# A change to a kernel

A Trainium2 kernel in Tile. Each change is traced through the code before it is run; then its result is given, and at the end why.

## The inputs

From the reference program:

~~~python
D_MODEL = 1024
BATCH = 1
SEQ = 2048
DEPTH = 1
CHUNK = 64
N_META = 16
Q_BLOCK = 128
D_MIX = D_MODEL
D_POOL = D_MIX // 2
POOL_WINDOWS = (2, 4, 8, 16)
N_POOL_GROUPS = len(POOL_WINDOWS)
POOL_GROUP = D_POOL // N_POOL_GROUPS
N_HEADS = 4
QK_NOPE = 128
QK_ROPE = 64
V_HEAD = 128
D_ATTN = N_HEADS * V_HEAD
Q_LORA = 256
KV_LORA = 128
ROPE_THETA = 10000.0
EPS = 1e-6
SPLIT_POINTS = (D_POOL, 2 * D_POOL, 2 * D_POOL + Q_LORA,
                2 * D_POOL + Q_LORA + KV_LORA,
                2 * D_POOL + Q_LORA + KV_LORA + QK_ROPE)
D_IN = 2 * D_POOL + Q_LORA + KV_LORA + QK_ROPE + D_ATTN
kernel_name = "hymba_pool_mla_hybrid"
_drawn_inputs = setup_inputs
def setup_inputs(seed: int = 0) -> dict:
    key = jax.random.key(seed)
    ks = jax.random.split(key, 16)
    f32 = jnp.float32
    def nrm(k, shape, scale):
        return jax.random.normal(k, shape, f32) * scale
    return {
        "x": nrm(ks[0], (BATCH, SEQ, D_MODEL), 1.0),
        "meta_tokens": nrm(ks[1], (N_META, D_MODEL), 1.0),
        "norm_g": 1.0 + nrm(ks[2], (DEPTH, D_MODEL), 0.02),
        "w_in": nrm(ks[3], (DEPTH, D_MODEL, D_IN), D_MODEL ** -0.5),
        "q_norm_g": 1.0 + nrm(ks[4], (DEPTH, Q_LORA), 0.02),
        "w_q_b": nrm(ks[5], (DEPTH, Q_LORA, N_HEADS * (QK_NOPE + QK_ROPE)), Q_LORA ** -0.5),
        "kv_norm_g": 1.0 + nrm(ks[6], (DEPTH, KV_LORA), 0.02),
        "w_kv_b": nrm(ks[7], (DEPTH, KV_LORA, N_HEADS * (QK_NOPE + V_HEAD)), KV_LORA ** -0.5),
        "pool_w": nrm(ks[8], (DEPTH, N_POOL_GROUPS, POOL_GROUP, POOL_GROUP), POOL_GROUP ** -0.5),
        "pool_scale": 1.0 + nrm(ks[9], (DEPTH, D_POOL), 0.02),
        "w_out": nrm(ks[10], (DEPTH, D_MIX, D_MODEL), D_MIX ** -0.5),
        "final_norm_g": 1.0 + nrm(ks[11], (D_MODEL,), 0.02),
    }
def setup_inputs(seed=0):
    import zlib
    import numpy as np
    out = dict(_drawn_inputs(seed))
    spreads = {}
    factors = {'meta_tokens': 5.875,
     'norm_g': 5.569,
     'q_norm_g': 8.0,
     'kv_norm_g': 8.0,
     'pool_scale': 8.0,
     'final_norm_g': 2.827}
    for name, (base, spread) in spreads.items():
        noise = np.random.default_rng([zlib.crc32(name.encode()), seed]).standard_normal(out[name].shape)
        drawn = base * np.exp(spread * noise) if base else spread * noise
        out[name] = __import__('jax').numpy.asarray(drawn.astype(out[name].dtype))
    for name, factor in factors.items():
        out[name] = (out[name] * factor).astype(out[name].dtype)
    return out
~~~

## The kernel

This version passes the check below.

~~~python
from contextlib import ExitStack
import numpy as np
import concourse.bass as bass
import concourse.tile as tile
from concourse import mybir
from concourse.masks import make_identity
F32 = mybir.dt.float32
F32R = mybir.dt.float32r
F16 = mybir.dt.float16
AF = mybir.ActivationFunctionType
ALU = mybir.AluOpType
AX = mybir.AxisListType
P = 128
D = 1024
SEQ = 2048
META = 16
L = SEQ + META
H = 4
CH = 64
NCH = SEQ // CH
KT = D // P
NJ = (L + P - 1) // P
G = 256
NG = SEQ // G
EPS = 1e-6
ALPHA = float(192.0 ** -0.5)
WINDOWS = (2, 4, 8, 16)
SP = float(2.0 ** 14)
SV = float(2.0 ** 8)
UNSCALE = float(2.0 ** -23)
KLO = 1024
A_ROWS = (0, 1, 1, 1, 1, 1, 1, 1, 1, 1, 1, 1, 1)
A_BUFS = (2, 2, 4)
A_LAG = (2, 0)
B1_BUFS = (2, 2, 4)
B1_LAG = (3, 1)
B2_BUFS = (2, 2, 4)
B2_LAG = (3, 1)
NS = 6
HL_PIECE = 512
QB = "m"
HOIST = 2
XAT = 1
WDVE = (10, 0, 0)
STRICT = 0
WPIECE = 256
ORDER = (5, 6, 7, 4)
QG0 = 14
QP = 3
QP2 = 15
C1W = 2
C1_AT = 12
def f(ap):
    return ap.bitcast(F32)
def hymba(tc, hT, hcat, tab, w_tok, w_m, w_out, wqT, wqr, wkT, wv, pool_w,
          gains, gkv, gfin, out):
    nc = tc.nc
    es = ExitStack()
    PSUM = bass.MemoryType.PSUM
    def open_pool(name, bufs=1, side=None, space=None):
        kw = dict(name=name, bufs=bufs)
        if not space:
            kw["reuse_waits"] = "tile"
        if side:
            kw["side"] = side
        if space:
            kw["space"] = space
        cm = tc.tile_pool(**kw)
        return cm, cm.__enter__()
    def close_pool(cm):
        cm.__exit__(None, None, None)
    ps_cm, psp = open_pool("psp", space=PSUM)
    def bank(tag, name):
        return psp.tile([P, 512], F32, name=name, tag=tag, bufs=NS if tag == "s" else 8 - NS)
    dr_cm, drp = open_pool("drp", space=bass.MemoryType.DRAM)
    const_cm, cp = open_pool("const", side="left")
    ident = cp.tile([P, P], F32, name="ident")
    make_identity(nc, ident)
    expo = cp.tile([P, 2], F32, name="expo")
    nc.gpsimd.memset(expo, -0.5)
    inv2 = cp.tile([P, 2], F32, name="inv2")
    nc.gpsimd.memset(inv2[:, 0:1], 1.0 / 256.0)
    nc.gpsimd.memset(inv2[:, 1:2], 1.0 / 128.0)
    gains_t = cp.tile([P, KT + 2 + 1 + H], F32, name="gains_t")
    nc.scalar.dma_start(out=gains_t, in_=gains)
    gin_t, gq_t, gkv_t, psc_t = gains_t[:, 0:8], gains_t[:, 8:10], gains_t[:, 10:11], gains_t[:, 11:15]
    warm = cp.tile([P, 1], F32, name="warm")
    nc.scalar.activation(out=warm, in_=expo[:, 0:1], func=AF.Exp)
    psh_t = cp.tile([P, H], F32, name="psh_t")
    nc.vector.tensor_scalar(out=psh_t, in0=psc_t, scalar1=0.5, scalar2=None, op0=ALU.mult)
    rall = cp.tile([P, 18], F32, name="rall")
    nc.gpsimd.memset(rall, 1.0)
    ca_cm, cap = open_pool("ca", side="left")
    kv_cm, kv = open_pool("kv", side="left")
    klo = kv.tile([P, 2, 2, KLO + META], F32R, name="klo")
    kx_cm, kx = open_pool("kx", side="right")
    khi = kx.tile([P, 2, 2, L - KLO], F32R, name="khi", tag="khi", bufs=1, padded_shape=[P, 2, 2, 1088])
    vh = kv.tile([P, NJ, P], F16, name="vh")
    vl = kv.tile([P, NJ, P], F16, name="vl")
    nc.gpsimd.memset(vh[:, NJ - 1, :], 0.0)
    nc.gpsimd.memset(vl[:, NJ - 1, :], 0.0)
    weh = kv.tile([P, 2, H, P], F32R, name="weh")
    wel = kv.tile([P, 2, H, P], F32R, name="wel")
    wrh = kv.tile([P, 2, G], F32R, name="wrh")
    wrl = kv.tile([P, 2, G], F32R, name="wrl")
    wvh = kv.tile([P, H, P], F32R, name="wvh")
    wvl = kv.tile([P, H, P], F32R, name="wvl")
    gqa = kv.tile([P, 2], F32, name="gqa")
    gks = kv.tile([P, 1], F32, name="gks")
    q_cm, qp = open_pool("qp", side="left")
    a_cm, ap = open_pool("ph0", side="right")
    s_cm, at = open_pool("attA", side="right")
    xb = {}
    def load_tile(j, parts=1):
        c0 = j * P
        T = min(P, L - c0)
        raw = ap.tile([P, KT, P], F32, name=f"raw{j}", tag="raw", bufs=2)
        xb[j] = (T, raw)
        kk = KT // parts
        for k in range(0, KT, kk):
            nc.sync.dma_start(out=raw[:, k:k + kk, :T], in_=hT[:, k:k + kk, c0:c0 + T])
            yield
    def load_rest(j):
        c0 = j * P
        T, raw = xb[j]
        xt = ap.tile([P, D], F32, name=f"xt{j}", tag="xt", bufs=2)
        nc.sync.dma_start(out=xt[:T], in_=hcat[c0:c0 + T, :])
        tb = ap.tile([P, 2, 64], F32, name=f"tb{j}", tag="tb", bufs=3)
        nc.sync.dma_start(out=tb[:T], in_=tab[c0:c0 + T].rearrange("t (a b) -> t a b", a=2))
        xb[j] = (T, raw, xt, tb)
    wth = ap.tile([P, KT, 448], F32R, name="wth")
    wtl = ap.tile([P, KT, 448], F32R, name="wtl")
    first = [load_tile(0, 4), load_tile(1, 4)]
    for k in range(0, KT, 2):
        wpool, wtag, wbufs = ((ap, "xt", 2), (qp, "oh", 1), (ap, "xt", 2), (qp, "ol", 1))[k // 2]
        wraw = wpool.tile([P, 2, 448], F32, name=f"wraw{k}", tag=wtag, bufs=wbufs, padded_shape=[P, 2, 512])
        if k == 0:
            nc.sync.dma_start(out=wraw[:, 0], in_=w_tok[:, 0])
            for x in first:
                next(x)
            nc.sync.dma_start(out=wraw[:, 1], in_=w_tok[:, 1])
        else:
            nc.sync.dma_start(out=wraw, in_=w_tok[:, k:k + 2])
            for x in first:
                next(x)
        for e in range(2):
            nc.scalar.mul(out=wth[:, k + e], in_=wraw[:, e], mul=gin_t[:, k + e:k + e + 1])
            nc.vector.scalar_tensor_tensor(out=wtl[:, k + e], in0=wraw[:, e], scalar=gin_t[:, k + e:k + e + 1],
                                           in1=f(wth[:, k + e]), op0=ALU.mult, op1=ALU.subtract)
    load_rest(0)
    load_rest(1)
    cq = {}
    def cq_parts(t0, n):
        parts = []
        t = max(t0, META)
        while t < t0 + n:
            r = t - META
            s = r // 512
            e = min(t0 + n, META + (s + 1) * 512)
            if s not in cq:
                cq[s] = cap.tile([P, 2, 512], F32, name=f"cq{s}", tag="ca", bufs=5)
            parts.append((s, r - s * 512, t - t0, e - t))
            t = e
        return parts
    p0 = {}
    def phase0(js):
        for j in js:
            p0[j] = (ap.tile([P, KT, P], F32R, name=f"xh{j}", tag="xh", bufs=2),
                     ap.tile([P, KT, P], F32R, name=f"xl{j}", tag="xl", bufs=2),
                     bank("s", f"tok{j}"))
        kk = 8 // len(js) // len(js)
        for k in range(0, KT, kk):
            for j in js:
                T, raw = xb[j][:2]
                xh, xl, ps = p0[j]
                nc.scalar.copy(out=xh[:, k:k + kk, :T], in_=raw[:, k:k + kk, :T])
                nc.vector.tensor_sub(out=xl[:, k:k + kk, :T], in0=raw[:, k:k + kk, :T], in1=f(xh[:, k:k + kk, :T]))
        for k in range(KT):
            for j in js:
                T = xb[j][0]
                xh, xl, ps = p0[j]
                for i, (a, w) in enumerate(((xh, wth), (xh, wtl), (xl, wth))):
                    nc.tensor.matmul(ps[:T, :448], lhsT=a[:, k, :T], rhs=w[:, k], start=k + i == 0, stop=k == KT - 1 and i == 2)
    def post0(j):
        T, raw, xt, tb = xb.pop(j)
        ps = p0.pop(j)[2]
        r = rall[:T, j:j + 1]
        ss = ap.tile([P, 1], F32, name=f"ss{j}", tag="ss", bufs=3)
        nc.scalar.activation(out=xt[:T], in_=xt[:T], func=AF.Square, accum_out=ss[:T])
        nc.gpsimd.tensor_scalar(out=ss[:T], in0=ss[:T], scalar1=1.0 / D, scalar2=EPS, op0=ALU.mult, op1=ALU.add)
        nc.gpsimd.tensor_tensor(out=r, in0=ss[:T], in1=expo[:T, 0:1], op=ALU.pow)
        s2 = ap.tile([P, 256], F32, name=f"s2{j}", tag="s2", bufs=1)
        st = ap.tile([P, 2], F32, name=f"st{j}", tag="st", bufs=3)
        nc.scalar.activation(out=s2[:T], in_=ps[:T, 0:256], func=AF.Square, scale=r, accum_out=st[:T, 0:1])
        nc.scalar.activation(out=s2[:T, :P], in_=ps[:T, 256:384], func=AF.Square, scale=r, accum_out=st[:T, 1:2])
        nc.gpsimd.tensor_tensor(out=st[:T], in0=st[:T], in1=inv2[:T], op=ALU.mult)
        nc.gpsimd.tensor_scalar(out=st[:T], in0=st[:T], scalar1=EPS, scalar2=None, op0=ALU.add)
        nc.gpsimd.tensor_tensor(out=st[:T], in0=st[:T], in1=expo[:T], op=ALU.pow)
        nc.gpsimd.tensor_scalar(out=st[:T], in0=st[:T], scalar1=r, scalar2=1.0, op0=ALU.mult, op1=ALU.mult)
        u = ap.tile([P, 512], F32, name=f"u{j}", tag="u", bufs=2)
        ra = ap.tile([P, 2, 64], F32, name=f"ra{j}", tag="ra", bufs=2)
        kr = ps[:T, 384:448]
        nc.vector.scalar_tensor_tensor(out=ra[:T, 0], in0=kr, scalar=r, in1=tb[:T, 0], op0=ALU.mult, op1=ALU.mult)
        nc.vector.scalar_tensor_tensor(out=ra[:T, 1, 0:32], in0=ps[:T, 416:448], scalar=r, in1=tb[:T, 1, 0:32], op0=ALU.mult, op1=ALU.mult)
        nc.vector.scalar_tensor_tensor(out=ra[:T, 1, 32:64], in0=ps[:T, 384:416], scalar=r, in1=tb[:T, 1, 32:64], op0=ALU.mult, op1=ALU.mult)
        nc.gpsimd.tensor_tensor(out=u[:T, 384:512].rearrange("p (a b) -> p a b", a=2),
                                in0=ra[:T, 0:1].broadcast_to([T, 2, 64]), in1=ra[:T, 1:2].broadcast_to([T, 2, 64]), op=ALU.add)
        nc.vector.tensor_scalar(out=u[:T, 0:256], in0=ps[:T, 0:256], scalar1=st[:T, 0:1], scalar2=None, op0=ALU.mult)
        nc.vector.tensor_scalar(out=u[:T, 256:384], in0=ps[:T, 256:384], scalar1=st[:T, 1:2], scalar2=None, op0=ALU.mult)
        nc.scalar.mul(out=vh[:T, j], in_=u[:T, 256:384], mul=SV)
        nc.vector.scalar_tensor_tensor(out=vl[:T, j], in0=u[:T, 256:384], scalar=SV, in1=vh[:T, j], op0=ALU.mult, op1=ALU.subtract)
        pt = bank("s", f"pt{j}").rearrange("p (a b) -> p a b", a=4)
        for a in range(4):
            nc.tensor.transpose(out=pt[:, a, :T], in_=u[:T, a * P:(a + 1) * P], identity=ident[:T, :T])
        c0 = j * P
        for (s, r0, o2, n2) in cq_parts(c0, T):
            nc.vector.tensor_copy(out=cq[s][:, :, r0:r0 + n2], in_=pt[:, 0:2, o2:o2 + n2])
        for t, b0, b1 in ((klo, 0, KLO + META), (khi, KLO, L)):
            lo, hi = max(c0, b0), min(c0 + T, b1)
            if lo < hi:
                dst, src = t[:, :, :, lo - b0:hi - b0], pt[:, 2:4, lo - c0:hi - c0]
                nc.scalar.copy(out=dst[:, 0], in_=src)
                nc.vector.tensor_sub(out=dst[:, 1], in0=src, in1=f(dst[:, 0]))
    def prep_attention():
        gk_bc = ap.tile([P, P], F32, name="gk_bc", tag="u", bufs=2, padded_shape=[P, 512])
        nc.scalar.dma_start(out=gk_bc, in_=gkv.partition_broadcast(P))
        wk_r = ap.tile([P, H, P], F32, name="wk_r", tag="u", bufs=2)
        nc.scalar.dma_start(out=wk_r, in_=wkT.rearrange("p (h c) -> p h c", h=H))
        wq_r = ap.tile([P, H, 256], F32, name="wq_r", tag="xt", bufs=2)
        nc.scalar.dma_start(out=wq_r, in_=wqT.rearrange("p (h i) -> p h i", h=H))
        wr_r = ap.tile([P, 2, 256], F32, name="wr_r", tag="raw", bufs=2, padded_shape=[P, 2, 512])
        nc.scalar.dma_start(out=wr_r, in_=wqr)
        wv_r = ap.tile([P, H, P], F32, name="wv_r", tag="raw", bufs=2, padded_shape=[P, KT, P])
        nc.scalar.dma_start(out=wv_r, in_=wv.rearrange("p (h d) -> p h d", h=H))
        nc.vector.tensor_scalar(out=gqa, in0=gq_t, scalar1=ALPHA, scalar2=None, op0=ALU.mult)
        nc.vector.tensor_scalar(out=gks, in0=gkv_t, scalar1=UNSCALE, scalar2=None, op0=ALU.mult)
        nc.vector.tensor_tensor(out=wk_r, in0=wk_r, in1=gk_bc.rearrange("p (o c) -> p o c", o=1).broadcast_to([P, H, P]), op=ALU.mult)
        for i in range(2):
            pw = bank("m", f"we{i}").rearrange("p (h c) -> p h c", h=H)
            for h in range(H):
                nc.tensor.matmul(pw[:, h], lhsT=wq_r[:, h, i * P:(i + 1) * P], rhs=wk_r[:, h], start=True, stop=True)
            nc.scalar.mul(out=weh[:, i], in_=pw, mul=gqa[:, i:i + 1])
            nc.vector.scalar_tensor_tensor(out=wel[:, i], in0=pw, scalar=gqa[:, i:i + 1], in1=f(weh[:, i]), op0=ALU.mult, op1=ALU.subtract)
            nc.scalar.mul(out=wrh[:, i], in_=wr_r[:, i], mul=gqa[:, i:i + 1])
            nc.vector.scalar_tensor_tensor(out=wrl[:, i], in0=wr_r[:, i], scalar=gqa[:, i:i + 1], in1=f(wrh[:, i]), op0=ALU.mult, op1=ALU.subtract)
        nc.scalar.mul(out=wvh, in_=wv_r, mul=gks[:, 0:1])
        nc.vector.scalar_tensor_tensor(out=wvl, in0=wv_r, scalar=gks[:, 0:1], in1=f(wvh), op0=ALU.mult, op1=ALU.subtract)
    qs = {}
    def qprep(g):
        c, o = cq[g // 2], (g % 2) * G
        ch = qp.tile([P, 2, G], F32R, name=f"ch{g}", tag="ch", bufs=1)
        cl = qp.tile([P, 2, G], F32R, name=f"cl{g}", tag="cl", bufs=1)
        nc.scalar.copy(out=ch, in_=c[:, :, o:o + G])
        nc.vector.tensor_sub(out=cl, in0=c[:, :, o:o + G], in1=f(ch))
        qh = qp.tile([P, 4, H, CH], F32R, name=f"qh{g}", tag="qh", bufs=2)
        ql = qp.tile([P, 4, H, CH], F32R, name=f"ql{g}", tag="ql", bufs=2)
        qr = qp.tile([P, 4, H, CH], F32R, name=f"qr{g}", tag="qr", bufs=2)
        for hp in range(2):
            ps = bank(QB, f"qa{g}_{hp}").rearrange("p (h c t) -> p h c t", h=2, c=4)
            for h2 in range(2):
                h = 2 * hp + h2
                i = 0
                for k in range(2):
                    for (w, x) in ((weh, ch), (wel, ch), (weh, cl)):
                        nc.tensor.matmul(ps[:, h2].rearrange("p c t -> p (c t)"), lhsT=w[:, k, h], rhs=x[:, k], start=i == 0, stop=i == 5)
                        i += 1
            dst = qh[:, :, 2 * hp:2 * hp + 2].rearrange("p c h t -> p h c t")
            nc.scalar.copy(out=dst, in_=ps)
            nc.vector.tensor_sub(out=ql[:, :, 2 * hp:2 * hp + 2].rearrange("p c h t -> p h c t"), in0=ps, in1=f(dst))
        tb = qp.tile([P, 2, 2, 64], F32, name=f"qtb{g}", tag="qtb", bufs=2)
        nc.sync.dma_start(out=tb, in_=tab[META + g * G:META + (g + 1) * G].rearrange("(s t) (a b) -> t s a b", s=2, a=2))
        ps = bank(QB, f"qp{g}")
        for s in range(2):
            i = 0
            for k in range(2):
                for (x, w) in ((ch, wrh), (ch, wrl), (cl, wrh)):
                    nc.tensor.matmul(ps[:, s * 256:(s + 1) * 256], lhsT=x[:, k, s * P:(s + 1) * P], rhs=w[:, k], start=i == 0, stop=i == 5)
                    i += 1
        p5 = ps.rearrange("p (s h d) -> p s h d", s=2, h=H)
        ra = qp.tile([P, 2, H, 64], F32, name=f"qra{g}", tag="ch", bufs=1)
        rb = qp.tile([P, 2, H, 64], F32, name=f"qrb{g}", tag="cl", bufs=1)
        for s in range(2):
            p4, cos, sin = p5[:, s], tb[:, s, 0:1], tb[:, s, 1:2]
            nc.vector.tensor_tensor(out=ra[:, s], in0=p4, in1=cos.broadcast_to([P, H, 64]), op=ALU.mult)
            nc.vector.tensor_tensor(out=rb[:, s, :, 0:32], in0=p4[:, :, 32:64], in1=sin[:, :, 0:32].broadcast_to([P, H, 32]), op=ALU.mult)
            nc.vector.tensor_tensor(out=rb[:, s, :, 32:64], in0=p4[:, :, 0:32], in1=sin[:, :, 32:64].broadcast_to([P, H, 32]), op=ALU.mult)
            nc.gpsimd.tensor_tensor(out=ra[:, s], in0=ra[:, s], in1=rb[:, s], op=ALU.add)
        pt = bank(QB, f"qt{g}").rearrange("p (s j c t) -> p s j c t", s=2, j=2, c=2)
        for s in range(2):
            for j in range(2):
                nc.tensor.transpose(out=pt[:, s, j].rearrange("p c t -> p (c t)"), in_=ra[:, s, 2 * j:2 * j + 2].rearrange("p a b -> p (a b)"), identity=ident)
        for s in range(2):
            for e in range(2):
                dst = qr[:, 2 * s:2 * s + 2, e::2].rearrange("p c h t -> p h c t")
                src = pt[e * 64:(e + 1) * 64, s]
                nc.scalar.copy(out=dst[0:64], in_=src)
                nc.vector.tensor_sub(out=dst[64:128], in0=src, in1=f(dst[0:64]))
        qs[g] = (qh, ql, qr)
    pts = {}
    seen = []
    lastq = [None]
    def scores(c, p, pool, bufs):
        qh, ql, qr = qs[c // 4]
        cc = c % 4
        n = META + CH * (c + 1)
        npad = (n + P - 1) // P * P
        nmax = META + CH * (bufs[0] + 1)
        ntm = (nmax + P - 1) // P
        blocks = []
        for t, b0, b1 in ((klo, 0, n),) if n <= KLO + META else ((klo, 0, KLO), (khi, KLO, n)):
            m = b1 - b0
            nb = (m + 511) // 512
            per = (m // 16 + nb - 1) // nb * 16
            blocks += [(o + b0, min(per, m - o), t, o) for o in range(0, m, per)]
        nb = len(blocks)
        st = qp.tile([P, 16], F32, name=f"st{c}_{p}", tag="st", bufs=6)
        mx, sm = st[:, 0:nb], st[:, 5:5 + nb]
        nm, tot, rs, ri = st[:, 10:11], st[:, 11:12], st[:, 12:13], st[:, 13:14]
        def q(t, rows=P):
            return t[:rows, cc, 2 * p:2 * p + 2].rearrange("p h t -> p (h t)")
        pss = []
        for bi, (o, w, kt, ko) in enumerate(blocks):
            ps = bank("s", f"s{c}_{p}_{bi}")
            sl = slice(ko, ko + w)
            nc.tensor.matmul(ps[:, :w], lhsT=q(qh), rhs=kt[:, 0, 0, sl], start=True, stop=False)
            nc.tensor.matmul(ps[:, :w], lhsT=q(qh), rhs=kt[:, 1, 0, sl], start=False, stop=False)
            nc.tensor.matmul(ps[:, :w], lhsT=q(ql), rhs=kt[:, 0, 0, sl], start=False, stop=False)
            nc.tensor.matmul(ps[:, :w], lhsT=q(qr), rhs=kt[:, 0, 1, sl], start=False, stop=False)
            lastq[0] = nc.tensor.matmul(ps[:, :w], lhsT=q(qr, 64), rhs=kt[:64, 1, 1, sl], start=False, stop=True)
            if nb > 1:
                nc.vector.reduce_max(out=mx[:, bi:bi + 1], in_=ps[:, :w], axis=AX.X)
            else:
                nc.vector.reduce_max(out=nm, in_=ps[:, :w], axis=AX.X, negate=True)
            pss.append(ps)
        if nb > 1:
            nc.vector.reduce_max(out=nm, in_=mx, axis=AX.X, negate=True)
        def get_pt():
            return pool.tile([P, 2 * npad // P, P], F16, name=f"pt{c}_{p}", tag="pt", bufs=bufs[3], padded_shape=[P, 2 * ntm, P])
        def get_hl():
            return pool.tile([P, 2 * npad], F16, name=f"hl{c}_{p}", tag="hl", bufs=bufs[2], padded_shape=[P, 2 * ntm * P])
        pre = None
        if pool not in seen:
            seen.append(pool)
            pre = (get_pt(), get_hl())
        pr = pool.tile([P, n], F32, name=f"p{c}_{p}", tag="p", bufs=bufs[1], padded_shape=[P, nmax])
        for bi, (o, w, _, _) in enumerate(blocks):
            nc.scalar.activation(out=pr[:, o:o + w], in_=pss[bi][:, :w], func=AF.Exp, bias=nm, accum_out=sm[:, bi:bi + 1])
        if nb > 1:
            nc.vector.reduce_sum(out=tot, in_=sm, axis=AX.X)
        else:
            tot = sm
        nc.vector.reciprocal(out=ri, in_=tot)
        nc.vector.tensor_scalar(out=rs, in0=ri, scalar1=SP, scalar2=None, op0=ALU.mult)
        def finish():
            hf = pre[1] if pre else get_hl()
            hl = hf.rearrange("p (a n) -> p a n", a=2)
            if npad > n:
                nc.gpsimd.memset(hl[:, :, n:], 0.0)
            np_ = max(1, round(n / HL_PIECE))
            step_ = (n // 16 + np_ - 1) // np_ * 16
            for o in range(0, n, step_):
                e = min(n, o + step_)
                nc.gpsimd.tensor_scalar(out=hl[:, 0, o:e], in0=pr[:, o:e], scalar1=ri, scalar2=SP, op0=ALU.mult, op1=ALU.mult)
                nc.vector.scalar_tensor_tensor(out=hl[:, 1, o:e], in0=pr[:, o:e], scalar=rs, in1=hl[:, 0, o:e], op0=ALU.mult, op1=ALU.subtract)
            pt = pre[0] if pre else get_pt()
            nc.sync.dma_start_transpose(out=pt, in_=hf)
            pts[(c, p)] = (pt, npad // P)
        return finish
    og = {}
    attn = {}
    def pv(c, p):
        g = c // 4
        if g not in og:
            og[g] = [qp.tile([P, H, 4, CH], F32R, name=f"oh{g}", tag="oh", bufs=1),
                     qp.tile([P, H, 4, CH], F32R, name=f"ol{g}", tag="ol", bufs=1), 0]
        oh, ol, _ = og[g]
        ps = bank("m", f"o{c}_{p}")
        pt, nt = pts.pop((c, p))
        i = 0
        for t in range(nt):
            for (v, a) in ((vh, 0), (vh, nt), (vl, 0)):
                nc.tensor.matmul(ps[:, :P], lhsT=v[:, t], rhs=pt[:, a + t], start=i == 0, stop=i == 3 * nt - 1)
                i += 1
        src = ps[:, :P].rearrange("p (h t) -> p h t", h=2)
        hs = slice(2 * p, 2 * p + 2)
        nc.scalar.copy(out=oh[:, hs, c % 4], in_=src)
        nc.vector.tensor_sub(out=ol[:, hs, c % 4], in0=src, in1=f(oh[:, hs, c % 4]))
        og[g][2] += 1
        if og[g][2] == 8:
            vproj(g)
    cab = []
    def vproj(g):
        oh, ol, _ = og.pop(g)
        pool = cab[0] if g >= 5 else cap
        t = pool.tile([P, H, G], F32, name=f"at{g}", tag="ca", bufs=3 if g >= 5 else 5)
        for hp in range(2):
            ps = bank("m", f"av{g}_{hp}")
            for h2 in range(2):
                h = 2 * hp + h2
                for i, (w, x) in enumerate(((wvh, oh), (wvl, oh), (wvh, ol))):
                    nc.tensor.matmul(ps[:, h2 * G:(h2 + 1) * G], lhsT=w[:, h], rhs=x[:, h].rearrange("p c t -> p (c t)"), start=i == 0, stop=i == 2)
            nc.scalar.copy(out=t[:, 2 * hp:2 * hp + 2].rearrange("p h t -> p (h t)"), in_=ps)
        attn[g] = t
    pend = []
    fin = []
    def step(c, p, pool, bufs, lag, delay):
        fin.append(scores(c, p, pool, bufs))
        while len(fin) > delay:
            fin.pop(0)()
        pend.append((c, p))
        while len(pend) > lag:
            if STRICT:
                with tc.issue_after(lastq[0].ins):
                    pv(*pend.pop(0))
            else:
                pv(*pend.pop(0))
    def flush():
        while fin:
            fin.pop(0)()
        while pend:
            pv(*pend.pop(0))
    SUBS = [(0, 272)] + [(272 + 256 * i, 256) for i in range(7)]
    MORDER = (0, 4, 1, 5, 2, 6, 3, 7, 8, 9, 10, 11)
    PASSES = ((0,), (1, 2, 3), (4, 5, 6, 7))
    cpools = []
    cnt = {"x": 0, "wr": 0, "wh": 0, "wl": 0}
    xs, wts, mixg, rbcs = {}, {}, {}, {}
    def wtile(tag, cols, dt, name):
        n = cnt[tag]
        cnt[tag] += 1
        pool = cpools[0 if len(cpools) == 1 or n % 4 < 2 else 1]
        return pool.tile([P, cols], dt, name=name, tag=tag, bufs=2, padded_shape=[P, 1088 if tag == "wr" else D])
    def xtile(name):
        n = cnt["x"]
        cnt["x"] += 1
        if n % 4 == 0:
            t = kx.tile([P, 2, 2176], F32R, name=name, tag="khi", bufs=1)[:, :, :2048 + (128 if n == 0 else 0)]
        else:
            t = cpools[1].tile([P, 2, 2048], F32R, name=name, tag=f"y{n % 4}", bufs=1)
        return t[:, 0], t[:, 1]
    def load_x(i):
        o, n = SUBS[i]
        h_, l_ = xtile(f"y{i}")
        xh = h_[:, :KT * n].rearrange("p (k t) -> p k t", k=KT)
        xl = l_[:, :KT * n].rearrange("p (k t) -> p k t", k=KT)
        for k0 in (0, 4):
            raw = wtile("wr", 4 * n, F32, f"yr{i}_{k0}").rearrange("p (k t) -> p k t", k=4)
            nc.sync.dma_start(out=raw, in_=hT[:, k0:k0 + 4, o:o + n])
            for k in range(k0, k0 + 4):
                nc.scalar.mul(out=xh[:, k], in_=raw[:, k - k0], mul=gin_t[:, k:k + 1])
                nc.vector.scalar_tensor_tensor(out=xl[:, k], in0=raw[:, k - k0], scalar=gin_t[:, k:k + 1], in1=f(xh[:, k]),
                                               op0=ALU.mult, op1=ALU.subtract)
        xs[i] = (xh, xl)
        pool, b = (cpools[0], 1) if i == 0 else (cpools[1], 4)
        rbcs[i] = pool.tile([P, n], F32, name=f"rbc{i}", tag="rbc", bufs=b)
        nc.scalar.dma_start(out=rbcs[i], in_=rd[o:o + n].partition_broadcast(P))
    def load_w(ps_, m):
        wr = wtile("wr", D, F32, f"wr{ps_}_{m}")
        nc.sync.dma_start(out=wr, in_=w_m[m])
        wh = wtile("wh", D, F32R, f"wh{ps_}_{m}")
        wl = wtile("wl", D, F32R, f"wl{ps_}_{m}")
        for n, o in enumerate(range(0, D, WPIECE)):
            sl = slice(o, o + WPIECE)
            nc.scalar.copy(out=wh[:, sl], in_=wr[:, sl])
            eng = nc.vector if WDVE[ps_] >> n & 1 else nc.gpsimd
            eng.tensor_tensor(out=wl[:, sl], in0=wr[:, sl], in1=f(wh[:, sl]), op=ALU.subtract)
        wts[(ps_, m)] = (wh.rearrange("p (k c) -> p k c", k=KT), wl.rearrange("p (k c) -> p k c", k=KT))
    def mproj(ps_, m, i):
        o, n = SUBS[i]
        sk = n - G if m >= 4 else 0
        wh, wl = wts[(ps_, m)]
        xh, xl = xs[i]
        ps = bank("s", f"mp{i}_{m}")
        e = 0
        for k in range(KT):
            for (a, x) in ((wh, xh), (wl, xh), (wh, xl)):
                nc.tensor.matmul(ps[:, :n - sk], lhsT=a[:, k], rhs=x[:, k, sk:n], start=e == 0, stop=e == 3 * KT - 1)
                e += 1
        return ps
    def pool_in(g, i, ps):
        n = SUBS[i][1]
        c1, carry = cw["pool"], cw["carry"]
        u = c1.tile([P, 16 + n], F32, name=f"u{i}_{g}", tag="u", bufs=2, padded_shape=[P, 288])
        nc.gpsimd.tensor_copy(out=u[:, 0:16], in_=carry[:, g])
        nc.vector.tensor_tensor(out=u[:, 16:16 + n], in0=ps[:, :n], in1=rbcs[i], op=ALU.mult)
        nc.gpsimd.tensor_copy(out=carry[:, g], in_=u[:, n:n + 16])
        src, lo, stp = u, 0, 1
        for q in range(g + 1):
            lo += stp
            dst = c1.tile([P, 16 + n], F32, name=f"w{i}_{g}_{q}", tag="win", bufs=2, padded_shape=[P, 288])
            nc.vector.tensor_add(out=dst[:, lo:16 + n], in0=src[:, lo:16 + n], in1=src[:, lo - stp:16 + n - stp])
            src = dst
            stp *= 2
        t0 = 16 + n - G
        pl = c1.tile([P, G], F32, name=f"pl{i}_{g}", tag="th", bufs=2)
        nc.vector.scalar_tensor_tensor(out=pl, in0=src[:, t0:16 + n], scalar=1.0 / WINDOWS[g], in1=u[:, t0:16 + n],
                                       op0=ALU.mult, op1=ALU.subtract)
        plh = c1.tile([P, G], F32R, name=f"plh{i}_{g}", tag="plh", bufs=2)
        pll = c1.tile([P, G], F32R, name=f"pll{i}_{g}", tag="pll", bufs=1)
        nc.scalar.copy(out=plh, in_=pl)
        nc.vector.tensor_sub(out=pll, in0=pl, in1=f(plh))
        return plh, pll
    def gate(m, i, ps):
        n = SUBS[i][1]
        gt = cw["pool"].tile([P, G], F32, name=f"gt{i}_{m}", tag="gt", bufs=3)
        th = cw["pool"].tile([P, G], F32, name=f"th{i}_{m}", tag="th", bufs=2)
        nc.vector.tensor_tensor(out=gt, in0=ps[:, :G], in1=rbcs[i][:, n - G:n], op=ALU.mult)
        nc.scalar.activation(out=th, in_=gt, func=AF.Tanh, scale=0.5)
        nc.vector.scalar_tensor_tensor(out=gt, in0=th, scalar=1.0, in1=gt, op0=ALU.add, op1=ALU.mult)
        return gt
    def pool_out(g, i, plh, pll, gt):
        pwh, pwl = cw["pw"]
        ps = bank("m", f"pm{i}_{g}")
        for e, (w, x) in enumerate(((pwh, plh), (pwl, plh), (pwh, pll))):
            nc.tensor.matmul(ps[:, :G], lhsT=w[:, g], rhs=x, start=e == 0, stop=e == 2)
        nc.vector.scalar_tensor_tensor(out=mixg[i][:, g], in0=ps[:, :G], scalar=psh_t[:, g:g + 1],
                                       in1=gt, op0=ALU.mult, op1=ALU.mult)
    cw = {}
    def pre_c(pool):
        cpools.append(pool)
        cw["pool"] = pool
        cw["carry"] = pool.tile([P, H, 16], F32, name="carry")
        nc.gpsimd.memset(cw["carry"], 0.0)
        mixg[0] = pool.tile([P, H, G], F32, name="mix0")
        load_x(0)
        load_w(0, MORDER[0])
        load_w(0, MORDER[1])
        pw_r = wtile("wr", H * P, F32, "pw_r")
        nc.sync.dma_start(out=pw_r, in_=pool_w)
        pwh = pool.tile([P, H, P], F32R, name="pwh")
        pwl = pool.tile([P, H, P], F32R, name="pwl")
        pw4 = pw_r.rearrange("p (g d) -> p g d", g=H)
        nc.scalar.copy(out=pwh, in_=pw4)
        nc.vector.tensor_sub(out=pwl, in0=pw4, in1=f(pwh))
        cw["pw"] = (pwh, pwl)
    wos = {}
    def load_wo(kp):
        woh, wol = (t.rearrange("p (k n) -> p k n", k=2) for t in xtile(f"wo{kp}"))
        for e in range(2):
            k = 2 * kp + e
            wr = wtile("wr", D, F32, f"wor{k}")
            nc.sync.dma_start(out=wr, in_=w_out[:, k])
            nc.scalar.copy(out=woh[:, e], in_=wr)
            nc.vector.tensor_sub(out=wol[:, e], in0=wr, in1=f(woh[:, e]))
            wos[k] = (woh[:, e], wol[:, e])
    delayed = []
    def run_pass(ps_):
        subs = PASSES[ps_]
        for pi in range(0, len(MORDER), 2):
            m0, m1 = MORDER[pi], MORDER[pi + 1]
            for n, i in enumerate(subs):
                if i not in xs:
                    load_x(i)
                for m in (m0, m1):
                    if (ps_, m) not in wts:
                        load_w(ps_, m)
                if n == len(subs) // 2 and pi + 2 < len(MORDER):
                    load_w(ps_, MORDER[pi + 2])
                    load_w(ps_, MORDER[pi + 3])
                q0 = mproj(ps_, m0, i)
                if m0 < 4:
                    pls = pool_in(m0, i, q0)
                else:
                    g0 = gate(m0, i, q0)
                g1 = gate(m1, i, mproj(ps_, m1, i))
                while delayed:
                    pool_out(*delayed.pop())
                if m0 < 4:
                    delayed.append((m0, i, *pls, g1))
                else:
                    t = attn[i]
                    for m, gt in ((m0, g0), (m1, g1)):
                        nc.gpsimd.tensor_tensor(out=t[:, m - 8], in0=t[:, m - 8], in1=gt, op=ALU.mult)
                if ps_ == 0 and XAT <= pi // 2 < XAT + 3:
                    load_x(1 + pi // 2 - XAT)
                if ps_ == 0 and pi == len(MORDER) - 2:
                    load_w(1, MORDER[0])
                    load_w(1, MORDER[1])
                if pi == len(MORDER) - 2:
                    if ps_ == 2:
                        load_wo(n)
                    elif ps_ == 1:
                        if n == 0:
                            load_x(4)
                            load_w(2, MORDER[0])
                            load_w(2, MORDER[1])
                        load_x(5 + n)
            del wts[(ps_, m0)], wts[(ps_, m1)]
    rows = [(c, p) for c in range(8) for p in range(2)]
    per_tile = {j: v for j, v in zip(range(4, 17), A_ROWS)}
    phase0((0, 1))
    for j in range(2, NJ):
        for _ in load_tile(j):
            pass
        phase0((j,))
        post0(j - 2)
        load_rest(j)
        if j == 2:
            prep_attention()
        if j == QG0:
            qprep(ORDER[0])
        if j == NJ - 1:
            post0(j - 1)
            post0(j)
        if j == 4:
            qprep(0)
        if j == 7:
            qprep(1)
        for _ in range(per_tile.get(j, 0)):
            step(*rows.pop(0), at, (7,) + A_BUFS, *A_LAG)
    while rows:
        step(*rows.pop(0), at, (7,) + A_BUFS, *A_LAG)
    pr0 = tc.cur_priority
    flush()
    rt = ap.tile([18, P], F32, name="rt", tag="u", bufs=2, padded_shape=[18, 512])
    prt = bank("m", "prt")
    nc.tensor.transpose(out=prt[:18, :P], in_=rall, identity=ident)
    nc.scalar.copy(out=rt, in_=prt[:18, :P])
    rd = drp.tile([18 * P], F32, name="rd")
    nc.scalar.dma_start(out=rd.rearrange("(a b) -> a b", b=P), in_=rt)
    close_pool(s_cm)
    close_pool(a_cm)
    cb_cm, cbp = open_pool("cab", side="right")
    cab.append(cbp)
    s_cm, at = open_pool("attB", side="right")
    order = ORDER
    for gi, g in enumerate(order):
        for c in range(4 * g + 3, 4 * g - 1, -1):
            if c % 4 == QP:
                qprep(order[gi + 1] if gi + 1 < 4 else 3)
            for p in range(2):
                if gi == 0 and c % 4 == 3 and p < HOIST:
                    with tc.high_priority(offset=tc.cur_priority - pr0):
                        step(c, p, at, (NCH - 1,) + B1_BUFS, *B1_LAG)
                else:
                    step(c, p, at, (NCH - 1,) + B1_BUFS, *B1_LAG)
    if QP2 == 15:
        qprep(2)
    for p in range(2):
        step(15, p, at, (NCH - 1,) + B1_BUFS, *B1_LAG)
    flush()
    close_pool(s_cm)
    c1_cm, c1 = open_pool("c1", side="right")
    s_cm, at = open_pool("attC", side="right")
    for c in range(14, 7, -1):
        if c == QP2:
            qprep(2)
        for p in range(2):
            step(c, p, at, (14,) + B2_BUFS, *B2_LAG)
        if c == C1_AT:
            pre_c(c1)
    flush()
    close_pool(s_cm)
    close_pool(q_cm)
    close_pool(kv_cm)
    mx_cm, mxp = open_pool("mixp", side="left")
    for i in range(1, NG):
        mixg[i] = mxp.tile([P, H, G], F32, name=f"mix{i}")
    gf = mxp.tile([P, D], F32, name="gf")
    c2_cm, c2 = open_pool("c2", side="right")
    cpools.append(c2)
    run_pass(0)
    run_pass(1)
    run_pass(2)
    nc.scalar.dma_start(out=gf, in_=gfin.partition_broadcast(P))
    for t in range(SEQ // P):
        xr = wtile("wr", D, F32, f"xr{t}")
        nc.sync.dma_start(out=xr, in_=hcat[META + t * P:META + (t + 1) * P, :])
        mh = wtile("wh", D, F32R, f"mh{t}").rearrange("p (k t) -> p k t", k=KT)
        ml = wtile("wl", D, F32R, f"ml{t}").rearrange("p (k t) -> p k t", k=KT)
        a = attn[t // 2][:, :, (t % 2) * P:(t % 2 + 1) * P]
        m = mixg[t // 2][:, :, (t % 2) * P:(t % 2 + 1) * P]
        nc.scalar.copy(out=mh[:, 0:4], in_=m)
        nc.scalar.copy(out=mh[:, 4:8], in_=a)
        nc.gpsimd.tensor_tensor(out=ml[:, 0:4], in0=m, in1=f(mh[:, 0:4]), op=ALU.subtract)
        nc.vector.tensor_sub(out=ml[:, 4:8], in0=a, in1=f(mh[:, 4:8]))
        ss = c2.tile([P, 4], F32, name=f"oss{t}", tag="oss", bufs=3)
        for hf in range(2):
            ps = bank("s", f"op{t}_{hf}")
            sl = slice(hf * 512, hf * 512 + 512)
            i = 0
            for k in range(KT):
                wh, wl = wos[k]
                for (x, w) in ((mh, wh), (mh, wl), (ml, wh)):
                    nc.tensor.matmul(ps, lhsT=x[:, k], rhs=w[:, sl], start=i == 0, stop=i == 3 * KT - 1)
                    i += 1
            nc.vector.tensor_add(out=xr[:, sl], in0=ps, in1=xr[:, sl])
            sq = mxp.tile([P, 512], F32, name=f"osq{t}_{hf}", tag="osq", bufs=1)
            nc.scalar.activation(out=sq, in_=xr[:, sl], func=AF.Square, accum_out=ss[:, hf:hf + 1])
        nc.gpsimd.tensor_tensor(out=ss[:, 2:3], in0=ss[:, 0:1], in1=ss[:, 1:2], op=ALU.add)
        nc.gpsimd.tensor_scalar(out=ss[:, 2:3], in0=ss[:, 2:3], scalar1=1.0 / D, scalar2=EPS, op0=ALU.mult, op1=ALU.add)
        nc.gpsimd.tensor_tensor(out=ss[:, 3:4], in0=ss[:, 2:3], in1=expo[:, 0:1], op=ALU.pow)
        nc.vector.scalar_tensor_tensor(out=xr, in0=xr, scalar=ss[:, 3:4], in1=gf, op0=ALU.mult, op1=ALU.mult)
        nc.sync.dma_start(out=out[t * P:(t + 1) * P, :], in_=xr)
    close_pool(c2_cm)
    close_pool(c1_cm)
    close_pool(cb_cm)
    close_pool(kx_cm)
    close_pool(mx_cm)
    close_pool(ca_cm)
    close_pool(const_cm)
    close_pool(dr_cm)
    close_pool(ps_cm)
def rope_constants():
    a = np.arange(32, dtype=np.float32) / np.float32(32)
    inv = np.float32(1.0) / (10000.0 ** a.astype(np.float64)).astype(np.float32)
    ang = (np.arange(L, dtype=np.float32)[:, None] * inv[None, :]).astype(np.float64)
    c, s = np.cos(ang).astype(np.float32), np.sin(ang).astype(np.float32)
    return np.ascontiguousarray(np.concatenate([c, c, -s, s], axis=1))
def layout(x, meta_tokens, norm_g, w_in, q_norm_g, w_q_b, kv_norm_g, w_kv_b,
           pool_w, pool_scale, w_out, final_norm_g):
    A = lambda v: np.ascontiguousarray(np.asarray(v))
    x, meta_tokens = A(x), A(meta_tokens)
    hcat = A(np.concatenate([meta_tokens, x[0]], axis=0))
    w_in = A(w_in)[0]
    wq = A(w_q_b)[0].reshape(256, H, 192)
    wkv = A(w_kv_b)[0].reshape(128, H, 256)
    wm = np.concatenate([w_in[:, :1024], w_in[:, 1472:1984]], axis=1)
    return {
        "hT": A(hcat.T.reshape(KT, P, L).transpose(1, 0, 2)),
        "hcat": hcat,
        "tab": rope_constants(),
        "w_tok": A(w_in[:, 1024:1472].reshape(KT, P, 448).transpose(1, 0, 2)),
        "w_m": A(wm.reshape(KT, P, 12, P).transpose(2, 1, 0, 3).reshape(12, P, D)),
        "w_out": A(A(w_out)[0].reshape(KT, P, D).transpose(1, 0, 2)),
        "wqT": A(wq[:, :, :128].transpose(2, 1, 0).reshape(P, H * 256)),
        "wqr": A(wq[:, :, 128:].reshape(2, P, 256).transpose(1, 0, 2)),
        "wkT": A(wkv[:, :, :128].transpose(2, 1, 0).reshape(P, H * P)),
        "wv": A(wkv[:, :, 128:].reshape(P, H * P)),
        "pool_w": A(A(pool_w)[0].transpose(1, 0, 2).reshape(P, H * P)),
        "gains": A(np.concatenate([A(norm_g)[0].reshape(KT, P).T, A(q_norm_g)[0].reshape(2, P).T,
                                   A(kv_norm_g)[0].reshape(1, P).T, A(pool_scale)[0].reshape(H, P).T], axis=1)),
        "gkv": A(A(kv_norm_g)[0]),
        "gfin": A(final_norm_g),
    }
def kernel(x, meta_tokens, norm_g, w_in, q_norm_g, w_q_b, kv_norm_g, w_kv_b,
           pool_w, pool_scale, w_out, final_norm_g):
    import concourse.bacc as bacc
    from concourse.bass_utils import run_bass_kernel_spmd
    arrays = layout(x, meta_tokens, norm_g, w_in, q_norm_g, w_q_b, kv_norm_g, w_kv_b,
                    pool_w, pool_scale, w_out, final_norm_g)
    nc = bacc.Bacc("TRN2", target_bir_lowering=False, num_devices=1)
    args = [nc.dram_tensor(f"{k}_in", v.shape, mybir.dt.from_np(v.dtype), kind="ExternalInput").ap()
            for k, v in arrays.items()]
    out = nc.dram_tensor("out_dram", (SEQ, D), F32, kind="ExternalOutput").ap()
    with tile.TileContext(nc, schedule_with_timeline_sim=True) as tc:
        hymba(tc, *args, out)
    r = run_bass_kernel_spmd(nc, [{f"{k}_in": v for k, v in arrays.items()}], core_ids=[0])
    return r.results[0]["out_dram"].reshape(1, SEQ, D)
~~~

## The check

Each version is built for the chip and then run in the instruction-level simulator with its race detector on. The run must end, and the outputs must be finite and agree with the reference within bounds. A version can fail by a data race, a semaphore race, a deadlock, NaN or inf, wrong values, a read of memory that it has not written, or a refusal by the build. The simulator fills memory that was never written with NaN and refuses most reads of bytes that still belong to an earlier tile. Tile gives a tile its slot at its first write; tiles of one tag take their slots in the order in which the code first writes them, while other ready work may be reordered; a deadlock over slots is found when the kernel is built.

## Change 1, to the kernel above

~~~diff
--- before.py
+++ after.py
@@ -25,9 +25,10 @@
 EPS = 1e-6
 ALPHA = float(192.0 ** -0.5)
 WINDOWS = (2, 4, 8, 16)
-SP = float(2.0 ** 14)
 SV = float(2.0 ** 8)
-UNSCALE = float(2.0 ** -23)
+UNSCALE = float(2.0 ** -9)
+LNP = float(14.0 * np.log(2.0))
+LPOOL = (0, 1, 0, 1, 0)
 KLO = 1024
 A_ROWS = (0, 1, 1, 1, 1, 1, 1, 1, 1, 1, 1, 1, 1)
 A_BUFS = (2, 2, 4)
@@ -37,7 +38,6 @@
 B2_BUFS = (2, 2, 4)
 B2_LAG = (3, 1)
 NS = 6
-HL_PIECE = 512
 QB = "m"
 HOIST = 2
 XAT = 1
@@ -297,6 +297,23 @@
                 nc.vector.tensor_sub(out=dst[64:128], in0=src, in1=f(dst[0:64]))
         qs[g] = (qh, ql, qr)
     pts = {}
+    rsum = {}
+    rbs = {}
+    def recips(g):
+        rs = rsum.pop(g)[0]
+        ri = qp.tile([P, 8], F32, name=f"ri{g}", tag="ri", bufs=2)
+        nc.vector.reciprocal(out=ri, in_=rs.rearrange("p c a -> p (c a)"))
+        ps = bank("m", f"rt{g}")
+        nc.tensor.transpose(out=ps[:8, :P], in_=ri, identity=ident)
+        rt = qp.tile([8, P], F32, name=f"rt{g}", tag="rt", bufs=1)
+        nc.scalar.copy(out=rt, in_=ps[:8, :P])
+        rd_ = drp.tile([8, 2, CH], F32, name=f"rd{g}")
+        nc.scalar.dma_start(out=rd_.rearrange("a h t -> a (h t)"), in_=rt)
+        rb = qp.tile([P, 2, 2, 4, CH], F32, name=f"rb{g}", tag="rb", bufs=1)
+        for p in range(2):
+            for h in range(2):
+                nc.scalar.dma_start(out=rb[:, p, h], in_=rd_.rearrange("(c a) h t -> a h c t", a=2)[p, h].partition_broadcast(P))
+        rbs[g] = rb
     seen = []
     lastq = [None]
     def scores(c, p, pool, bufs):
@@ -315,7 +332,11 @@
         nb = len(blocks)
         st = qp.tile([P, 16], F32, name=f"st{c}_{p}", tag="st", bufs=6)
         mx, sm = st[:, 0:nb], st[:, 5:5 + nb]
-        nm, tot, rs, ri = st[:, 10:11], st[:, 11:12], st[:, 12:13], st[:, 13:14]
+        nm, nb_ = st[:, 10:11], st[:, 11:12]
+        g = c // 4
+        if g not in rsum:
+            rsum[g] = [qp.tile([P, 4, 2], F32, name=f"rs{g}", tag="rs", bufs=2), 0]
+        tot = rsum[g][0][:, cc, p:p + 1]
         def q(t, rows=P):
             return t[:rows, cc, 2 * p:2 * p + 2].rearrange("p h t -> p (h t)")
         pss = []
@@ -342,26 +363,27 @@
         if pool not in seen:
             seen.append(pool)
             pre = (get_pt(), get_hl())
+        nc.vector.tensor_scalar(out=nb_, in0=nm, scalar1=LNP, scalar2=None, op0=ALU.add)
         pr = pool.tile([P, n], F32, name=f"p{c}_{p}", tag="p", bufs=bufs[1], padded_shape=[P, nmax])
+        hf = pre[1] if pre else get_hl()
+        hl = hf.rearrange("p (a n) -> p a n", a=2)
+        if npad > n:
+            nc.gpsimd.memset(hl[:, :, n:], 0.0)
         for bi, (o, w, _, _) in enumerate(blocks):
-            nc.scalar.activation(out=pr[:, o:o + w], in_=pss[bi][:, :w], func=AF.Exp, bias=nm, accum_out=sm[:, bi:bi + 1])
+            sl = slice(o, o + w)
+            nc.scalar.activation(out=pr[:, sl], in_=pss[bi][:, :w], func=AF.Exp, bias=nb_,
+                                 accum_out=sm[:, bi:bi + 1] if nb > 1 else tot)
         if nb > 1:
             nc.vector.reduce_sum(out=tot, in_=sm, axis=AX.X)
-        else:
-            tot = sm
-        nc.vector.reciprocal(out=ri, in_=tot)
-        nc.vector.tensor_scalar(out=rs, in0=ri, scalar1=SP, scalar2=None, op0=ALU.mult)
+        for bi, (o, w, _, _) in enumerate(blocks):
+            sl = slice(o, o + w)
+            nc.scalar.copy(out=hl[:, 0, sl], in_=pr[:, sl])
+            eng = nc.gpsimd if LPOOL[bi] else nc.vector
+            eng.tensor_tensor(out=hl[:, 1, sl], in0=pr[:, sl], in1=hl[:, 0, sl], op=ALU.subtract)
+        rsum[g][1] += 1
+        if rsum[g][1] == 8:
+            recips(g)
         def finish():
-            hf = pre[1] if pre else get_hl()
-            hl = hf.rearrange("p (a n) -> p a n", a=2)
-            if npad > n:
-                nc.gpsimd.memset(hl[:, :, n:], 0.0)
-            np_ = max(1, round(n / HL_PIECE))
-            step_ = (n // 16 + np_ - 1) // np_ * 16
-            for o in range(0, n, step_):
-                e = min(n, o + step_)
-                nc.gpsimd.tensor_scalar(out=hl[:, 0, o:e], in0=pr[:, o:e], scalar1=ri, scalar2=SP, op0=ALU.mult, op1=ALU.mult)
-                nc.vector.scalar_tensor_tensor(out=hl[:, 1, o:e], in0=pr[:, o:e], scalar=rs, in1=hl[:, 0, o:e], op0=ALU.mult, op1=ALU.subtract)
             pt = pre[0] if pre else get_pt()
             nc.sync.dma_start_transpose(out=pt, in_=hf)
             pts[(c, p)] = (pt, npad // P)
@@ -399,7 +421,8 @@
                 h = 2 * hp + h2
                 for i, (w, x) in enumerate(((wvh, oh), (wvl, oh), (wvh, ol))):
                     nc.tensor.matmul(ps[:, h2 * G:(h2 + 1) * G], lhsT=w[:, h], rhs=x[:, h].rearrange("p c t -> p (c t)"), start=i == 0, stop=i == 2)
-            nc.scalar.copy(out=t[:, 2 * hp:2 * hp + 2].rearrange("p h t -> p (h t)"), in_=ps)
+            nc.vector.tensor_tensor(out=t[:, 2 * hp:2 * hp + 2].rearrange("p h t -> p (h t)"), in0=ps,
+                                    in1=rbs[g][:, hp].rearrange("p h c t -> p (h c t)"), op=ALU.mult)
         attn[g] = t
     pend = []
     fin = []
~~~

### Trace

1. The diff, hunk by hunk.
 - Constants: `SP` goes; `UNSCALE` 2^-23 becomes 2^-9; `LNP` = 14 ln 2 and `LPOOL` (five entries) are new; `HL_PIECE` goes.
 - `recips(g)`: new `qp` tags `ri` (bufs 2), `rt` (1), `rb` (1); one `m` bank; a DRAM tile `rd{g}`; one store and four broadcast loads.
 - `scores`: `st` column 11 becomes `nb_`; `qp` tag `rs` (bufs 2) holds the row sums.
 - `scores`, body: the `hl` writes move from `finish` into `scores`: ACT copy for the high half, Pool or DVE subtract for the low half.
 - `vproj`: the ACT copy becomes a DVE multiply by `rbs[g]`.

2. Scale. Formerly the probabilities carried 2^14 and V 2^8, so 2^-23 left a factor 1/2 for the tanh gate. Now `exp(s - max + LNP)` carries 2^14, but so does its sum, and `reciprocal` cancels both. Only 2^8 and 1/2 remain, which is 2^-9. This closes.

3. Does FP16 overflow? The largest value is exp(LNP) = 16384, below 65504. The low half is the FP16 rounding residue, at most about 4 to 8. `oh` and `ol` hold unnormalised sums in 32 bits, well inside range. Closed.

4. Block columns. For c=31, n = 2064: `klo` gives 1024 columns in 2 blocks, `khi` gives 1040 in 3 (per = 352). So nb = 5: `mx` is columns 0..4, `sm` 5..9, `nm` 10, `nb_` 11, all distinct. `LPOOL[bi]` reaches index 4. For c=0, n = 80, nb = 1, and the accumulator goes straight to `tot`. For c=15, n = 1040 is still the single `klo` case, with 3 blocks. Closed.

5. Is every byte of `hl` written before the transpose? Blocks tile 0..n, and `nc.gpsimd.memset(hl[:, :, n:], 0.0)` covers n..npad in both halves. For c=0 that is 80..128. Pool touches only SBUF here, since `pr` and `hl` are SBUF tiles. Closed.

6. Slot order of `hl` (bufs 2). With delay 1, `scores` k writes hl(k), then `finish` k-1 issues its transpose. hl(k+1) needs the slot of hl(k-1), whose last reader is already written ahead of it. The first call of each pool takes `pt` and `hl` through `pre`, and `finish` uses that same `pre[0]`. No cycle.

7. `recips` indices. Score rows are (h t), 128 partitions; `rs` flattens to column 2c+p. The transpose gives 8 rows of 128, stored as `rd_[2c+p, h, t]`. The view `"(c a) h t -> a h c t"` at [p, h] is [4, 64], broadcast to [128, 4, 64], the shape of `rb[:, p, h]`. In `vproj` the bank columns are h2*256 + c*64 + t, matching `"p h c t -> p (h c t)"`, 512 wide. Writer and reader agree; the multiply has one PSUM input and one SBUF input, which the Trainium skill's PSUM page permits for VectorE.

8. Lifetimes. `rsum` group 3 opens at c=15 and finishes at c=12, group 2 then at c=8; at most two are open. `recips(g)` runs in the eighth `scores`, and `vproj(g)` follows within lag 3, while the next `recips` is eight steps later. So one slot of `rb` and of `rt` suffices. All eight columns of `rs` are written before the reciprocal. The `m` bank of `rt{g}` is freed by the ACT copy that follows. The DRAM store and load name the same tile, so Tile orders them. Closed.

9. Space: the change adds to `qp`, and `qp` lives until attention ends. Growth per partition: `rb` 2*2*4*64*4 = 4096, `rt` 128*4 = 512, `ri` 2*32 = 64, `rs` 2*32 = 64; 4736 bytes. Nothing shrinks: `st`, `p`, `hl` and `pt` keep their sizes. Does it fit at the tightest point?

10. Left side, tile bytes without padding.
 - `const`: 512+8+8+60+4+16+72 = 680.
 - `ca`: 5*4096 = 20480.
 - `kv`: `klo` 16640, `vh`+`vl` 8704, `weh`+`wel` 8192, `wrh`+`wrl` 4096, `wvh`+`wvl` 4096, gains 12; 41740.
 - `qp` before: `ch`+`cl` 4096, `qh`,`ql`,`qr` 3*8192 = 24576, `qtb` 2048, `st` 384, `oh`+`ol` 8192; 39296. After: 44032.
 - Left total after: 106932.

11. Right side in the last attention phase, where `kx`, `cab`, `c1` and `attC` are open together with all of the left.
 - `kx`: 2*2*1088*4 = 17408.
 - `cab`: 3*4096 = 12288.
 - `c1`: `u` 2304, `win` 2304, `th` 2048, `plh` 2048, `pll` 1024, `gt` 3072, `carry` 256, `mix0` 4096, `pwh`+`pwl` 4096, `wr` 2*4352 = 8704, `wh`+`wl` 16384, `rbc` 1088; 47424.
 - `attC`, bufs[0] = 14: nmax = 976, ntm = 8; `p` 2*3904 = 7808, `hl` 2*4096 = 8192, `pt` 4*4096 = 16384; 32384.
 - Right total: 109504.

12. Sum: 106932 + 109504 = 216436 bytes. The Trainium skill's SBUF page gives about 208 KiB usable on trn2 (224 less 16 of descriptor scratch), which is 212992. The excess is 3444 bytes. Before the change the sum was 211700, which fits with about 1.3 KB left, so the count agrees with the version that passes.

13. Cross-check on the first phase: left 106932, `kx` 17408, `ph0` (`raw` 8192, `xt` 8192, `tb` 1536, `wth`+`wtl` 28672, `xh`+`xl` 16384, `ss` 12, `st` 24, `s2` 1024, `u` 4096, `ra` 1024) 69156, `attA` (4224+5120+10240) 19584; total 213080, also past 212992, by 88 bytes. Phase B: 106932+17408+12288+68736 = 205364, which fits. The final phase does not hold `qp`, since `close_pool(q_cm)` precedes it.

14. Could `c1` be smaller while `attC` is open? `u`, `win` and `gt` are first written after `attC` closes, but they belong to `c1`, which stays open to the end under `attC` on the same side. A pool reserves bufs slots per tag, so they count. The page says "≈208 KiB", so the exact edge carries some doubt, and that is the only opening for a pass.

15. Weighing: arithmetic, indices, slot order and cross-engine ordering close. The one fault is capacity: `rb` and its companions push the phase with `c1` and `attC` about 3.4 KB past the usable partition, and the first phase slightly past it. It would be met at build time, on every schedule, before any value is computed. The forecast is a refusal for lack of SBUF space.

Verdict before the run: the build refuses it (chance of passing: 17 in 100).

### Result

The version was refused by the build.

~~~text
ValueError: Not enough space for pool "attA" with 19.125 kb per partition, max_allocated=0 in MemoryType.SB. There was 18.5625 kb per partition left
  Pool allocated at kernel.py:69
  line 770, in kernel: hymba(tc, *args, out)
  line 726, in hymba: close_pool(ps_cm)
  line 71, in close_pool: cm.__exit__(None, None, None)
~~~

## Trying a fix

Step 13 found it: `attA` needs 19584 bytes, the message's 19.125 kb, but 19008 remain, 18.5625 kb. The shortage is 576 bytes, with tile padding included. The new `rb` tag sets it off; staging reciprocals in the equally large `at` tile serves phases A and C.

~~~diff
--- before.py
+++ after.py
@@ -310,8 +310,10 @@
         rd_ = drp.tile([8, 2, CH], F32, name=f"rd{g}")
         nc.scalar.dma_start(out=rd_.rearrange("a h t -> a (h t)"), in_=rt)
-        rb = qp.tile([P, 2, 2, 4, CH], F32, name=f"rb{g}", tag="rb", bufs=1)
+        pool = cab[0] if g >= 5 else cap
+        rb = pool.tile([P, H, G], F32, name=f"at{g}", tag="ca", bufs=3 if g >= 5 else 5)
         for p in range(2):
             for h in range(2):
-                nc.scalar.dma_start(out=rb[:, p, h], in_=rd_.rearrange("(c a) h t -> a h c t", a=2)[p, h].partition_broadcast(P))
+                nc.scalar.dma_start(out=rb[:, 2 * p + h].rearrange("p (c t) -> p c t", c=4),
+                                    in_=rd_.rearrange("(c a) h t -> a h c t", a=2)[p, h].partition_broadcast(P))
         rbs[g] = rb
     seen = []
@@ -414,6 +416,5 @@
     def vproj(g):
         oh, ol, _ = og.pop(g)
-        pool = cab[0] if g >= 5 else cap
-        t = pool.tile([P, H, G], F32, name=f"at{g}", tag="ca", bufs=3 if g >= 5 else 5)
+        t = rbs.pop(g)
         for hp in range(2):
             ps = bank("m", f"av{g}_{hp}")
@@ -422,6 +423,6 @@
                 for i, (w, x) in enumerate(((wvh, oh), (wvl, oh), (wvh, ol))):
                     nc.tensor.matmul(ps[:, h2 * G:(h2 + 1) * G], lhsT=w[:, h], rhs=x[:, h].rearrange("p c t -> p (c t)"), start=i == 0, stop=i == 2)
-            nc.vector.tensor_tensor(out=t[:, 2 * hp:2 * hp + 2].rearrange("p h t -> p (h t)"), in0=ps,
-                                    in1=rbs[g][:, hp].rearrange("p h c t -> p (h c t)"), op=ALU.mult)
+            dst = t[:, 2 * hp:2 * hp + 2].rearrange("p h t -> p (h t)")
+            nc.vector.tensor_tensor(out=dst, in0=ps, in1=dst, op=ALU.mult)
         attn[g] = t
     pend = []
~~~

Removing 4096 bytes clears `attA`. With padding, `attC` reaches 212512 bytes against 212832 inferred from the message, leaving 320. `at0` now precedes `cq3`, but these fill the fourth and fifth `ca` slots; later `at` tiles find their `cq` readers already written. The in-place multiply reads each element it replaces. The narrow margin, the multidimensional `partition_broadcast` and unrun arithmetic remain risks, but passing is likelier than failing. Chance of passing: 80 in 100.

The patched version passed the check.

The pass confirms that the pools now fit and that the values stay in bounds; it was not run on a chip. It does not prove the byte totals. The patch cures the fault: the tag `rb` is gone from `qp` while the broadcast and multiply remain. It gives up the late first write of `at{g}`, which now holds a `ca` slot from `recips` on.

## Why change 1 failed

The message bears out the rule that decides: a pool must fit in what the open pools leave of a partition, and in Tile each tag holds its `bufs` slots for as long as its pool is open. `qp` stays open until attention ends. Before the change it had none of `rb`, `rt`, `ri` and `rs`, so `attA` found 4736 bytes more.

On a chip. The build refuses this version, so no program exists and nothing reaches a chip.

The trace in hindsight. Steps 9 and 10 decided it, naming `rb` and its companions as the growth in `qp`. The 19584 bytes of step 13 match the message exactly.

Step 13's "by 88 bytes" is false: the message's figures give 576. The sum left out Tile's 32-byte padding, about 328 bytes over `const`, `kv` and `ph0`; some 160 more are not explained by the printed lines.

The build reported `attA`, the smaller of the two excesses that step 15 lists. The excess beside `attC` is likely real, but no message shows it. Step 12's 3444 bytes, and its 1.3 KB spare before the change, leave out the same padding (172 bytes over `const` and `kv`) and the same 160 bytes: about 3776 and 960 are nearer. In the patched version step 12's sum falls to 212340, or 212512 with padding.

The result settles step 14's doubt about the edge, for `attA` only.

To carry over. When a change adds tags, slots or bytes to an SBUF pool, add up every set of SBUF pools open together with it, with each tile rounded up to 32 bytes per partition, and check whether a slot already paid for could hold the new data.
